# A change to a kernel

A Trainium2 kernel in Tile. Each change is traced through the code before it is run; then its result is given, and at the end why.

## The inputs

From the reference program:

~~~python
D_MODEL = 1024
BATCH = 1
SEQ = 256
DEPTH = 1
D_MIX = D_MODEL
D_CONV = D_MIX // 2
CONV_GROUPS = 8
D_GLA = D_MIX - D_CONV
GLA_HEADS = 4
HEAD_V = D_GLA // GLA_HEADS
HEAD_K = HEAD_V // 2
D_GLA_K = GLA_HEADS * HEAD_K
GATE_RANK = 16
GATE_NORMALIZER = 16.0
CHUNK = 64
D_FF = 2816
CONV_WIDTH = 3
EPS = 1e-6
SPLIT_SIZES = (D_CONV, D_CONV, D_CONV,
               D_GLA_K, D_GLA_K, D_GLA, D_GLA,
               GATE_RANK, GATE_RANK)
D_IN = sum(SPLIT_SIZES)
QBLK = 128
P_DIM = 256
MLA_HEADS = 8
Q_LORA = 256
KV_LORA = 128
NOPE_D = 64
ROPE_D = 32
V_D = 64
ROPE_THETA = 10000.0
ML_HEADS = 4
ML_HD = 128
ML_W = ML_HEADS * ML_HD
CONV_K = 4
MIX_W = MLA_HEADS * V_D + ML_W
IN_W = Q_LORA + KV_LORA + ROPE_D + ML_W + ML_W + ML_HEADS + ML_HEADS
N_GROUPS = 4
EXPERTS_PER_GROUP = 8
N_EXPERTS = N_GROUPS * EXPERTS_PER_GROUP
TOP_K = 2
D_EXPERT = 256
MOE_BLK = 128
_drawn_inputs = setup_inputs
def setup_inputs(seed=0):
    out = dict(first_inputs(seed))
    for name, value in second_inputs(seed + 1).items():
        if name != "x":
            out[name + "_2"] = value
    return out
def setup_inputs(seed=0):
    import zlib
    import numpy as np
    out = dict(_drawn_inputs(seed))
    spreads = {}
    factors = {'gate_bias_fwd': 2.871,
     'gate_bias_bwd': 2.804,
     'q_norm_g_2': 8.0,
     'kv_norm_g_2': 7.984,
     'conv_b_2': 3.882,
     'b_igate_2': 64.0,
     'mh_norm_g_2': 13.791,
     'ml_skip_2': 24.863,
     'b_router_group_2': 64.0,
     'b_router_expert_2': 42.057,
     'norm_ple_g_2': 64.0,
     'norm_ffn_g_2': 6.189}
    for name, (base, spread) in spreads.items():
        noise = np.random.default_rng([zlib.crc32(name.encode()), seed]).standard_normal(out[name].shape)
        drawn = base * np.exp(spread * noise) if base else spread * noise
        out[name] = jnp.asarray(drawn.astype(out[name].dtype))
    for name, factor in factors.items():
        out[name] = (out[name] * factor).astype(out[name].dtype)
    return out
~~~

## The kernel

This version passes the check below. Parts that the changes do not touch are left out, as marked.

~~~python
import math
from contextlib import ExitStack
import numpy as np
import concourse.bass as bass
import concourse.tile as tile
from concourse import mybir
FT = mybir.dt.float32
FR = mybir.dt.float32r
BF = mybir.dt.bfloat16
I32 = mybir.dt.int32
U32 = mybir.dt.uint32
AF = mybir.ActivationFunctionType
OP = mybir.AluOpType
AX = mybir.AxisListType
PSUM = bass.MemoryType.PSUM
T = 256
D = 1024
KT = 8
FF = 22
EPS = 1e-6
LAG = 2
COLS = {}
def _col_layout():
    at = 0
    for name, n in (("g_mix", 8), ("g_mix_post", 8), ("g_ffn", 8), ("g_ffn_post", 8), ("conv_a", 12),
                    ("gate_bias", 4), ("head_norm", 1), ("conv_ffn", 132), ("g_mix2", 8), ("g_q", 2),
                    ("g_kv", 1), ("conv_w", 16), ("conv_b", 4), ("mh_norm", 4), ("ml_skip", 4),
                    ("g_moe", 8), ("g_ple", 8), ("gate_if", 2), ("rope", 4), ("slot", 16)):
        COLS[name] = (at, n)
        at += n
    return at
NCOL = _col_layout()
class Act:
    SETS = {AF.Exp: "natural_log_exp_and_others", AF.Ln: "natural_log_exp_and_others", AF.Silu: "silu_and_others",
            AF.Tanh: "silu_and_others", AF.Sin: "silu_and_others"}
    def __init__(self, tc):
        self.tc, self.eng = tc, tc.nc.scalar
        self.dma_start = self.eng.dma_start
        self.now, self.users, self.load, self.block = None, [], None, None
    def order(self, later, earlier):
        self.tc.add_manual_dep(later, earlier.name, mybir.DependencyInfo(mybir.DependencyClass.NoSync,
                                                                         mybir.DependencyReason.DATA), reason="table set")
    def table(self, name):
        b = self.tc.nc.cur_bb
        if b is not self.block:
            self.block, self.users, self.load = b, [], None
        if name != self.now:
            ld = self.eng.preload_act_table_set(name).ins
            for u in self.users:
                self.order(ld, u)
            self.now, self.users, self.load = name, [], ld
    def activation(self, out, in_, func, **kw):
        name = self.SETS.get(func)
        if name:
            self.table(name)
        i = self.eng.activation(out, in_, func, **kw)
        if name:
            if self.load is not None:
                self.order(i.ins, self.load)
            self.users.append(i.ins)
        return i
class Kern:
    def __init__(self, ctx, tc, I, out, dump=None):
        self.ctx, self.tc, self.I, self.out, self.dump = ctx, tc, I, out, dump
        self.nc = tc.nc
        self.V, self.A, self.PE, self.SP, self.G = self.nc.vector, Act(tc), self.nc.tensor, self.nc.sync, self.nc.gpsimd
    def col(self, name, i=0, rows=slice(None)):
        at, n = COLS[name]
        return self.cols[rows, at + i:at + i + 1]
    def copy_r(self, out, in_, scale=1.0):
        self.A.activation(out, in_, AF.Copy, scale=scale)
    def split(self, hl, src, scale=None):
        if scale is None:
            self.A.activation(hl[:, 0], src, AF.Copy)
            self.V.tensor_tensor(hl[:, 1], src, hl[:, 0].bitcast(FT), op=OP.subtract)
        else:
            self.A.activation(hl[:, 0], src, AF.Copy, scale=scale)
            self.V.scalar_tensor_tensor(hl[:, 1], src, scale, hl[:, 0].bitcast(FT), op0=OP.mult, op1=OP.subtract)
    def mm3(self, ps, wH, wL, xH, xL, first, last):
        mm = self.PE.matmul
        mm(ps, wH, xH, start=first, stop=False, skip_group_check=True)
        mm(ps, wH, xL, start=False, stop=False, skip_group_check=True)
        mm(ps, wL, xH, start=False, stop=last, skip_group_check=True)
    def mm(self, ps, lhsT, rhs, first=True, last=True):
        self.PE.matmul(ps, lhsT, rhs, start=first, stop=last, skip_group_check=True)
    def rsqrt(self, out, src):
        self.A.activation(out, src, AF.Ln, bias=self.epsc[:, 0:1])
        self.A.activation(out, out, AF.Exp, scale=-0.5)
    def acc(self, name="acc"):
        return self.pp.tile([128, 512], FT, name=name, tag="acc", bufs=4)
    def bank(self, name="mm"):
        return self.pp.tile([128, 512], FT, name=name, tag="mm", bufs=4)
    def stream_init(self, raw, hl):
        self.raw_bufs, self.hl_bufs = raw, hl
        self.pages, self.where = [], []
        self.n_load = self.n_prep = self.n_take = 0
        self.raw_t, self.hl_t = {}, {}
    def stream_add(self, dram, n_units):
        for u in range(n_units):
            if u % 2 == 0:
                self.pages.append((dram[u // 2], min(2, n_units - u)))
            self.where.append((len(self.pages) - 1, u % 2))
    def _load(self):
        j = self.n_load
        if j < len(self.pages):
            src, n = self.pages[j]
            t = self.wring.tile([128, 2048], FT, name="raw", tag="raw", bufs=self.raw_bufs)
            self.SP.dma_start(t[:, 0:n * 1024], src[:, 0:n * 1024])
            self.raw_t[j] = t
            self.n_load += 1
    def _prep(self):
# ... lines 112 to 115 left out
        hl = self.wring.tile([128, 2, 1024], FR, name="hl", tag="hl", bufs=self.hl_bufs)
# ... lines 117 to 119 left out
        if i == self.pages[pg][1] - 1:
            del self.raw_t[pg]
            while self.n_load < min(len(self.pages), pg + 1 + self.raw_bufs):
                self._load()
    def take(self):
        u = self.n_take
        while self.n_prep <= u:
            self._prep()
        self.n_take += 1
        return self.hl_t.pop(u)
    def pump(self):
        while self.n_prep < min(self.n_take + self.hl_bufs - 1, len(self.where)):
            self._prep()
    def strips(self, extra=None, bank=None):
        bank = bank or self.bank
        ps = [bank(), bank()]
        for j in range(4):
            w = self.take().rearrange("p a (k n) -> p a k n", k=2)
            for k in range(2):
# ... lines 139 to 141 left out
                for s in range(4):
                    ms = slice(s * 128, (s + 1) * 128)
                    self.mm3(ps[s // 2][:, (s % 2) * T:(s % 2 + 1) * T], w[:, 0, k, ms], w[:, 1, k, ms],
                             self.xH[:, kt], self.xL[:, kt], kt == 0 and s % 2 == 0, kt == KT - 1)
            self.pump()
        return [p.rearrange("p (a t) -> p a t", a=2) for p in ps]
    def rows_product(self, acc, hls, acts, first, last):
        for b in range(4):
            for i, (hl, a) in enumerate(zip(hls, acts)):
                for s in range(2):
                    ms = slice((2 * b + s) * 128, (2 * b + s + 1) * 128)
                    self.mm3(acc[b][:, s * T:(s + 1) * T], hl[:, 0, ms], hl[:, 1, ms], a[:, 0], a[:, 1],
                             first and i == 0 and s == 0, last and i == len(hls) - 1)
    def run(self):
        tc, nc, ctx = self.tc, self.nc, self.ctx
        self.const = ctx.enter_context(tc.tile_pool(name="const", bufs=1))
        self.pp = ctx.enter_context(tc.tile_pool(name="psum", bufs=1, space=PSUM))
        self.wring_cm = tc.tile_pool(name="wring", bufs=1, side="right")
# ... lines 160 to 165 left out
        self.lp = ctx.enter_context(tc.tile_pool(name="long", bufs=1, reuse_waits="tile"))
        with tc.tile_pool(name="b1", bufs=1) as self.b1:
            bm_cm = tc.tile_pool(name="bm", bufs=1)
# ... lines 169 to 178 left out
    def consts(self):
        nc, V, A, G = self.nc, self.V, self.A, self.G
        c = self.const
        jp = self.bm.tile([128, 128], I32, name="jp")
        G.iota(jp, pattern=[[1, 128]], base=0, channel_multiplier=-1)
        self.ident = c.tile([128, 128], FT, name="ident")
        V.tensor_scalar(self.ident, jp, 0, None, op0=OP.is_equal)
        self.ident1 = self.bm.tile([128, 128], FT, name="ident1")
        V.tensor_scalar(self.ident1, self.ident, 1.0, None, op0=OP.add)
        self.upper = c.tile([128, 128], I32, name="upper")
        V.tensor_scalar(self.upper, jp, 0, None, op0=OP.is_gt)
        self.ones = c.tile([128, 128], FT, name="ones")
        G.memset(self.ones, 1.0)
        self.onesh = c.tile([128, 128], FT, name="onesh")
        G.memset(self.onesh, 1.0 / 128)
    def mixer(self, bm_cm):
        nc, V, A, G, PE, SP = self.nc, self.V, self.A, self.G, self.PE, self.SP
        I, b1, c, bm = self.I, self.b1, self.const, self.bm
        mm, mm3, col = self.mm, self.mm3, self.col
        self.cols = c.tile([128, NCOL], FT, name="cols")
        xT = self.xT = c.tile([128, KT, T], FT, name="xT", tag="c8")
        lr_raw = bm.tile([128, KT, 32], FT, name="lr_raw")
        gup = bm.tile([128, 512], FT, name="gup")
# ... lines 202 to 210 left out
        self.onesD = c.tile([128, 128], FT, name="onesD")
        G.memset(self.onesD, 1.0 / D)
        self.epsc = c.tile([128, 2], FT, name="epsc")
        G.memset(self.epsc[:, 0:1], EPS)
        G.memset(self.epsc[:, 1:2], 1.0)
        xHL = self.lp.tile([128, 2, KT, T], FR, name="xHL", tag="hlA")
        sq = b1.tile([128, KT, T], FT, name="sq", tag="w8", bufs=3)
        lrw = bm.tile([128, 2, KT, 32], FR, name="lrw")
# ... lines 219 to 231 left out
        rb = bm.tile([128, T], FT, name="rb")
        rb2 = bm.tile([128, T], FT, name="rb2")
        rb_b2 = rb[:, None, :].to_broadcast([128, 2, T])
        rb2_b2 = rb2[:, None, :].to_broadcast([128, 2, T])
        lrT = bm.tile([128, T], FT, name="lrT")
        V.memset(lrT, 0.0)
        p_lr = self.acc()
        def lr(kt):
            mm3(p_lr[0:32, 0:T], lrw[:, 0, kt], lrw[:, 1, kt], xH[:, kt], xL[:, kt], kt == 0, kt == KT - 1)
# ... lines 241 to 249 left out
        q = bm.tile([128, 2, T], FT, name="q")
        k = bm.tile([128, 2, T], FT, name="k")
# ... lines 252 to 254 left out
        mn = bm.tile([128, 4, T], FT, name="mn", tag="g4", bufs=6)
        e = bm.tile([128, 4, T], FT, name="e", tag="g4", bufs=6)
        cum = bm.tile([128, 4, 2, 128], FT, name="cum", tag="g4", bufs=6)
        cm = bm.tile([128, 4, 2, 128], FT, name="cm", tag="g4", bufs=6)
        ep = bm.tile([128, 4, T], FT, name="ep", tag="g4", bufs=6)
        en = bm.tile([128, 4, T], FT, name="en", tag="g4", bufs=6)
        fac = bm.tile([128, 4], FT, name="fac")
        qd = bm.tile([128, 2, 2, T], FT, name="qd", tag="m4", bufs=5)
        kd = bm.tile([128, 2, 2, T], FT, name="kd", tag="m4", bufs=5)
        for s in range(4):
            src = ppre[s // 2][:, (s % 2) * T:(s % 2 + 1) * T]
            A.activation(e[:, s], src, AF.Abs, bias=col("gate_bias", s))
            V.tensor_scalar(mn[:, s], src, col("gate_bias", s), 0.0, op0=OP.add, op1=OP.min)
        A.activation(e, e, AF.Exp, scale=-1.0)
        A.activation(e, e, AF.Ln, bias=self.epsc[:, 1:2])
# ... lines 270 to 301 left out
        rcol = bm.tile([128, 2], FT, name="rcol")
        v = bm.tile([128, 2, 512], FT, name="v", tag="m4", bufs=5)
# ... lines 304 to 307 left out
        at = bm.tile([128, 2, 2, 2, 128], FT, name="at")
# ... lines 309 to 320 left out
        ktok = bm.tile([128, 4, 128], FT, name="ktok")
# ... lines 322 to 328 left out
        sgo = bm.tile([128, 4, T], FT, name="sgo", tag="m4", bufs=5)
        for g, pg in enumerate(self.strips()):
            V.tensor_tensor(sgo[:, 2 * g:2 * g + 2], pg, rb_b2, op=OP.mult)
        st = bm.tile([128, 4, T], FT, name="st", tag="m4", bufs=5)
# ... lines 333 to 345 left out
        yHL = self.lp.tile([128, 2, KT, T], FR, name="yHL", tag="hlB")
        cvt = lambda n: bm.tile([128, 2, T], FT, name=n, tag="cv", bufs=5)
        def conv_out(i0, u, pb):
            a = cvt("ca")
            for i in range(2):
                A.activation(a[:, i], u[:, i], AF.Copy, scale=col("conv_a", 4 + i0 + i))
                V.scalar_tensor_tensor(a[:, i, 1:], u[:, i, :-1], col("conv_a", i0 + i), a[:, i, 1:], op0=OP.mult,
                                       op1=OP.add)
                V.scalar_tensor_tensor(a[:, i, :-1], u[:, i, 1:], col("conv_a", 8 + i0 + i), a[:, i, :-1], op0=OP.mult,
                                       op1=OP.add)
            V.tensor_tensor(a, a, rb_b2, op=OP.mult)
            V.tensor_tensor(a, pb, a, op=OP.mult)
            self.split(yHL[:, :, i0:i0 + 2], a)
# ... lines 359 to 364 left out
        osq = bm.tile([128, 4, T], FT, name="osq", tag="g4", bufs=6)
        ro = bm.tile([128, 4, T], FT, name="ro", tag="g4", bufs=6)
        ob = bm.tile([128, 4, T], FT, name="ob", tag="g4", bufs=6)
# ... lines 368 to 398 left out
        xHL = self.lp.tile([128, 2, KT, T], FR, name="xHL2", tag="hlA")
# ... lines 400 to 403 left out
    def boundary(self, acc, xT, g_post, g_next, xHL):
        V, A, b1, mm, col = self.V, self.A, self.b1, self.mm, self.col
        sq = b1.tile([128, KT, T], FT, name="sqy", tag="w8", bufs=3)
        y = b1.tile([128, KT, T], FT, name="yg", tag="w8", bufs=3)
# ... lines 408 to 415 left out
        r = b1.tile([128, T], FT, name="rp", tag="rp", bufs=2)
        self.rsqrt(r, ps[:, 0:T])
        rb = r[:, None].to_broadcast([128, 2, T])
        self.sq = b1.tile([128, KT, T], FT, name="sqx", tag="w8", bufs=3)
# ... lines 420 to 427 left out
    def norm_factor(self, out):
        ps = self.bank()
        for kt in range(KT):
            self.mm(ps[:, 0:T], self.onesD, self.sq[:, kt], kt == 0, kt == KT - 1)
        self.rsqrt(out, ps[:, 0:T])
    def feed_forward(self):
        V, A, b1, mm, col, tc = self.V, self.A, self.b1, self.mm, self.col, self.tc
        ff_cm = tc.tile_pool(name="ff", bufs=1, reuse_waits="tile")
        ff = ff_cm.__enter__()
        self.b2c_cm = tc.tile_pool(name="b2c", bufs=1, side="right", reuse_waits="tile")
        self.b2c = self.b2c_cm.__enter__()
        r2 = b1.tile([128, T], FT, name="rn", tag="rp", bufs=2)
        acc = [self.acc() for _ in range(4)]
        NG = FF // 2
        aHL = {}
        for n in range(NG + 1):
            if n < NG:
# ... lines 445 to 448 left out
                u = ff.tile([128, 4, T], FT, name="fu", tag="fu", bufs=2)
                w = ff.tile([128, 4, T], FT, name="fw", tag="fw", bufs=2)
# ... lines 451 to 463 left out
                aHL[n] = ff.tile([128, 2, 2, T], FR, name="aHL", tag="aHL", bufs=3)
                self.split(aHL[n], u[:, 2:4])
            if n:
                a = aHL.pop(n - 1)
                if n == NG:
                    self.rows_product(acc, [self.take(), self.take()], [a[:, :, 0], a[:, :, 1]], False, True)
                    self.pump()
                else:
                    for j in range(2):
                        self.rows_product(acc, [self.take()], [a[:, :, j]], n == 1 and j == 0, False)
                        self.pump()
            if n == 2:
# ... lines 476 to 478 left out
        self.r3 = self.b2c.tile([128, T], FT, name="r3")
        self.x2T = self.xT
        xHL = self.lp.tile([128, 2, KT, T], FR, name="x2HL", tag="hlA")
# ... lines 482 to 485 left out
    def bcast_rows(self, ap, n, rows=128):
        return bass.AP(tensor=ap.tensor, offset=ap.offset, ap=[[0, rows], [1, n]])
    def consts2(self, ff):
        V, A, G, SP, c, b2c, I, col = self.V, self.A, self.G, self.SP, self.const, self.b2c, self.I, self.col
        self.w_m = b2c.tile([128, 3, 4, 128], FT, name="w_m")
        SP.dma_start(self.w_m, I["w_m"])
        self.wr = c.tile([128, KT, 36], FT, name="wr")
        SP.dma_start(self.wr, I["w_r"])
        self.br = c.tile([128, 36], FT, name="br")
        SP.dma_start(self.br, self.bcast_rows(I["b_r"], 36))
        at = COLS["g_moe"][0]
        V.tensor_tensor(self.wr, self.wr, self.cols[:, at:at + KT, None].to_broadcast([128, KT, 36]), op=OP.mult)
        r = slice(64, 128)
        pi_ = ff.tile([128, T], I32, name="pos_i", tag="cv", bufs=3)
        G.dma_start(pi_[r], self.bcast_rows(I["pos"], T, 64))
        cs = self.cs = b2c.tile([128, T], FT, name="cs")
        G.memset(cs[0:64], 1.0)
        ang = ff.tile([128, T], FT, name="ang", tag="cv", bufs=3)
        kk = ff.tile([128, T], FT, name="kk", tag="cv", bufs=3)
# ... lines 505 to 509 left out
        for cc in (6.28125, 0.0019350051879882812, 3.0199159795074593e-07):
            V.scalar_tensor_tensor(ang[r], kk[r], -cc, ang[r], op0=OP.mult, op1=OP.add)
        V.tensor_scalar(ang[r], ang[r], col("rope", 2, r), 3.1415925, op0=OP.add, op1=OP.min)
        V.tensor_scalar(ang[r], ang[r], -3.1415925, None, op0=OP.max)
        A.activation(cs[r], ang[r], AF.Sin)
        V.tensor_scalar(cs[r], cs[r], col("rope", 3, r), None, op0=OP.mult)
        tri = self.tri = b2c.tile([128, 384], FT, name="tri")
# ... lines 517 to 520 left out
        sel = self.sel = b2c.tile([128, 4, 128], FT, name="sel")
# ... lines 522 to 524 left out
        rep = self.rep = b2c.tile([128, 64], FT, name="rep")
# ... lines 526 to 528 left out
        mrow = self.mrow = b2c.tile([128, 128], BF, name="mrow")
        mcol = self.mcol = b2c.tile([128, 2, 512], BF, name="mcol")
# ... lines 531 to 535 left out
        self.rows = b2c.tile([128, 3, T], FT, name="rows")
        G.memset(self.rows, 0.0)
    def block2(self):
        tc, nc, c = self.tc, self.nc, self.const
        V, A, G, PE, SP, I = self.V, self.A, self.G, self.PE, self.SP, self.I
        mm, mm3, col = self.mm, self.mm3, self.col
        lp = self.lp
        b2_cm = tc.tile_pool(name="b2", bufs=1, reuse_waits="tile")
# ... lines 544 to 547 left out
        rr = b2.tile([128, 2, T], FT, name="rr")
        cHL = b2.tile([128, 2, 3, T], FR, name="cHL")
        fz, iz, fe, bb, ur = [b2.tile([128, T], FT, name=n, tag="k1", bufs=5) for n in ("fz", "iz", "fe", "bb", "ur")]
        pHL = b2.tile([128, 2, 2, T], FR, name="pHL")
        xm = b2.tile([128, 4, T + 3], FT, name="xm")
        qT = b2.tile([128, 8, T], FT, name="qT")
        kT = b2.tile([128, 8, T], FT, name="kT")
        first_p = [b2.tile([128, 512], FT, name="p", tag="p", bufs=5)]
        first_pt = [b2.tile([128, 384], FT, name="pt", tag="pt", bufs=3)]
        va = b2.tile([128, 2, 512], FT, name="va")
        first_mx = [b2.tile([128, 2, 4], FT, name="mx", tag="mx", bufs=6)]
        pmi, pcq = self.strips()
        self.norm_factor(r3)
        cc = b2.tile([128, 3, T], FT, name="cc", tag="a4", bufs=2)
        csq = b2.tile([128, 3, T], FT, name="csq", tag="a4", bufs=2)
# ... lines 563 to 584 left out
        V.tensor_tensor(ur[64:128], ur[64:128], cs[64:128], op=OP.mult)
        V.tensor_scalar(fz[g], fz[g], col("gate_if", 1, g), 0.0, op0=OP.add, op1=OP.min)
        V.tensor_tensor_scan(out=bb[g], data0=fz[g], data1=fe[g], initial=0.0, op0=OP.add, op1=OP.subtract)
        V.scalar_tensor_tensor(rows[g, 0], iz[g], col("gate_if", 0, g), bb[g], op0=OP.add, op1=OP.subtract)
# ... lines 589 to 595 left out
        xc = b2.tile([128, 4, T], FT, name="xc")
        sz = b2.tile([128, 4, T], FT, name="sz")
# ... lines 598 to 635 left out
        yHL = lp.tile([128, 2, KT, T], FR, name="yHL2", tag="hlA")
        SC = 1.0 / math.sqrt(96)
        def soft(t, h0):
            n = 4 if t == 0 else 2
            ks = 128 * (t + 1)
            ps = self.bank()
# ... lines 642 to 645 left out
            mx = first_mx.pop() if first_mx else b2.tile([128, 2, 4], FT, name="mx", tag="mx", bufs=6)
            V.tensor_reduce(mx[:, 0, 0:n], pv, axis=AX.X, op=OP.max)
            V.tensor_scalar(mx[:, 0, 0:n], mx[:, 0, 0:n], -SC, None, op0=OP.mult)
            p = first_p.pop() if first_p else b2.tile([128, 512], FT, name="p", tag="p", bufs=5)
# ... lines 650 to 655 left out
        def attend(hp, p0, p1):
            po = self.acc()
            for s in range(2):
# ... lines 659 to 663 left out
                pt = first_pt.pop() if first_pt else b2.tile([128, 384], FT, name="pt", tag="pt", bufs=3)
                if s:
                    A.activation(pt, ps[:, 0:384], AF.Copy)
                else:
                    V.tensor_copy(pt, ps[:, 0:384])
                r = slice(64 * s, 64 * s + 64)
# ... lines 670 to 673 left out
        mq = b2.tile([128, 4, T], FT, name="mq", tag="a4", bufs=2)
        mk = b2.tile([128, 4, T], FT, name="mk", tag="a4", bufs=2)
        mv = b2.tile([128, 2, 4, 129], FT, name="mv")
        G.memset(mv[:, :, :, 128:129], 1.0)
        def ml_qk():
            for n, dst in ((0, mq), (1, mk)):
                for h in range(4):
                    if h % 2 == 0:
                        ps = self.bank()
                    mm(ps[:, (h % 2) * T:(h % 2 + 1) * T], w_m[:, n, h], xc[:, h])
                    if h % 2:
                        A.activation(dst[:, h - 1:h + 1], ps.rearrange("p (a t) -> p a t", a=2), AF.Copy)
            for h in range(4):
                V.tensor_scalar(xc[:, h], xc[:, h], col("ml_skip", h), None, op0=OP.mult)
        gc = b2.tile([128, 2, 2, 4], FT, name="gc")
        def ml_v():
            for t in range(2):
                ps = self.bank()
                for h in range(4):
                    mm(ps[:, h * 128:(h + 1) * 128], xm[:, h, 3 + t * 128:3 + (t + 1) * 128], w_m[:, 2, h])
                A.activation(mv[:, t, :, 0:128], ps.rearrange("p (h e) -> p h e", h=4), AF.Copy)
            pco = self.bank()
            for n, r in ((0, 0), (1, 2)):
                for t in range(2):
                    PE.transpose(pco[:, (2 * n + t) * 128:(2 * n + t + 1) * 128], rows[:, r, t * 128:(t + 1) * 128],
                                 self.ident)
            V.tensor_copy(gc.rearrange("p n t h -> p (n t) h"), pco.rearrange("p (a k) -> p a k", a=4)[:, :, 32:36])
        ams = {}
        def ml_scores(h):
# ... lines 703 to 707 left out
            w = b2.tile([128, 384], FT, name="mw", tag="mw", bufs=2)
# ... lines 709 to 712 left out
            am = ams[h] = b2.tile([128, 384], FT, name="am", tag="am", bufs=3)
            V.scalar_tensor_tensor(am, ps[:, 0:384], 128.0 ** -0.5, w, op0=OP.mult, op1=OP.mult)
        def ml_out(hp):
            pn = [self.bank(), self.bank()]
            dn = b2.tile([128, 4], FT, name="dn", tag="dn", bufs=2)
            st = b2.tile([128, 4, 6], FT, name="bst", tag="bst", bufs=2)
            mv_ = b2.tile([128, 4, 2], FT, name="bmv", tag="bmv", bufs=2)
            vr = b2.tile([128, 4], FT, name="vr", tag="vr", bufs=2)
            hn = b2.tile([128, 2, 2, 128], FT, name="hn", tag="hn", bufs=2)
            for t in range(2):
                for i in range(2):
                    h = 2 * hp + i
                    am = ams[h]
                    parts = [(am[:, 0:128], 0)] if t == 0 else [(am[:, 128:T], 0), (am[:, T:384], 1)]
                    for j, (a, s) in enumerate(parts):
                        mm(pn[t][:, i * 129:(i + 1) * 129], a, mv[:, s, h], j == 0, j == len(parts) - 1)
# ... lines 729 to 752 left out
            o = b2.tile([128, 2, T], FT, name="mo", tag="mo")
# ... lines 754 to 776 left out
        p3 = soft(0, 4)
        attend(1, p0, p2)
        p4, p5 = soft(1, 4), soft(1, 6)
        ml_v()
        ml_scores(0)
        attend(2, p3, p4)
        ml_scores(1)
        attend(3, p3, p5)
        ml_out(0)
        ml_scores(2)
        ml_scores(3)
        ml_out(1)
        b2_cm.__exit__(None, None, None)
        self.ring = self.ctx.enter_context(tc.tile_pool(name="ring", bufs=1, reuse_waits="tile"))
        self.load_pages(1 + self.NR)
        acc = [[self.acc() for n in range(2)] for t in range(2)]
        for t in range(2):
            for kt in range(KT):
                mm(acc[t][kt // 4][:, (kt % 4) * 128:(kt % 4 + 1) * 128], x2T[:, kt, t * 128:(t + 1) * 128], self.ident,
                   kt % 4 == 0, False)
        for kts in [(kt,) for kt in range(5)] + [(5, 6, 7)]:
            hls = [self.take() for _ in kts]
            for t in range(2):
                ts = slice(t * 128, (t + 1) * 128)
                for n in range(2):
                    ns = slice(n * 512, (n + 1) * 512)
                    for hl, kt in zip(hls, kts):
                        mm3(acc[t][n], yHL[:, 0, kt, ts], yHL[:, 1, kt, ts], hl[:, 0, ns], hl[:, 1, ns], False,
                            kt == KT - 1)
            self.pump()
        self.x3_ps = acc
        self.b2c_cm.__exit__(None, None, None)
        self.wring_cm.__exit__(None, None, None)
        if self.dump == "x3":
            x3 = c.tile([128, 2, D], FT, name="x3", tag="c8")
            for t in range(2):
                for n in range(2):
                    V.tensor_copy(x3[:, t, n * 512:(n + 1) * 512], acc[t][n])
            SP.dma_start(self.out, x3)
            return
        self.moe()
    NR, NX = 11, 4
    def page_init(self):
        self.n_page = 0
        self.page2 = self.lp.tile([128, 2, 2048], FT, name="pg2", tag="hlB")
        self.pl = self.page2[:, 0].rearrange("p (t n) -> p t n", t=2)
        self.pT = self.page2[:, 0, 1536:].rearrange("p (k t) -> p k t", k=2)
        self.SP.dma_start(self.pT, self.I["pT"])
        self.todo = [(2 * g + e, j) for g in range(16) for j in range(3) for e in range(2)]
        self.epages = {}
    def page(self, src, dt=FT):
        j = self.n_page % (2 + self.NR + self.NX)
        self.n_page += 1
        if j == 0:
            if dt != FT:
                return self.page(src, dt)
            t = self.page2[:, 1]
        elif j < 1 + self.NR:
            t = self.ring.tile([128, 2048], dt, name="pg", tag=f"pg{j}")
        elif j < 1 + self.NR + self.NX:
            t = self.mp.tile([128, 2048], dt, name="px", tag=f"px{j}")
        else:
            t = self.const.tile([128, 2048], dt, name="pc", tag="c8")
        if src is not None:
            self.SP.dma_start(t, src)
        return t
    def load_pages(self, n):
        while self.todo and self.n_page < n:
            e, j = self.todo.pop(0)
            self.epages[e, j] = self.page(self.I["we"][3 * e + j])
    def rsqrt_col(self, pool, out, x, n):
        V = self.V
        yi = pool.tile([128, n], I32, name="rs_i", tag="rs_i", bufs=2)
        t = pool.tile([128, n], FT, name="rs_t", tag="rs_t", bufs=2)
        V.tensor_scalar(yi, x.bitcast(I32), 1, None, op0=OP.logical_shift_right)
        V.tensor_scalar(yi, yi, -1, 0x5f3759df, op0=OP.mult, op1=OP.add)
        y = yi.bitcast(FT)
        for i in range(3):
            V.tensor_tensor(t, y, y, op=OP.mult)
            V.scalar_tensor_tensor(t, t, -0.5, x, op0=OP.mult, op1=OP.mult)
            V.scalar_tensor_tensor(out, t, 1.5, y, op0=OP.add, op1=OP.mult)
            y = out
    def moe(self):
        tc, nc, c, lp = self.tc, self.nc, self.const, self.lp
        V, A, G, PE, SP, I = self.V, self.A, self.G, self.PE, self.SP, self.I
        mm, mm3, col = self.mm, self.mm3, self.col
        ctx = self.ctx
        mp = self.mp = ctx.enter_context(tc.tile_pool(name="moe", bufs=1, side="right", reuse_waits="tile"))
        pages, load_pages = self.epages, self.load_pages
        load_pages(1 + self.NR + self.NX)
        ic = mp.tile([128, T], FT, name="ic")
        G.iota(ic.rearrange("p (e r) -> p e r", e=4), pattern=[[256, 4], [1, 64]], base=0, channel_multiplier=0,
               allow_small_or_imprecise_dtypes=True)
        ie = mp.tile([128, 32], FT, name="ie")
        G.iota(ie, pattern=[[256, 32]], base=0, channel_multiplier=0, allow_small_or_imprecise_dtypes=True)
        ig = mp.tile([128, 8], FT, name="ig")
        G.iota(ig, pattern=[[1024, 8]], base=0, channel_multiplier=0, allow_small_or_imprecise_dtypes=True)
        rev = mp.tile([128, 32], FT, name="rev")
        G.iota(rev, pattern=[[-1, 32]], base=32, channel_multiplier=0, allow_small_or_imprecise_dtypes=True)
        upb = mp.tile([128, 128], BF, name="upb")
        V.tensor_copy(upb, self.upper)
        onb = mp.tile([128, 128], BF, name="onb")
        V.memset(onb, 1.0)
        x3 = c.tile([128, 2, D], FT, name="x3", tag="c8")
        hr = lp.tile([128, 2, 2, D], FR, name="hr", tag="hlA")
        ss = mp.tile([128, 4], FT, name="ss")
        xt = mp.tile([128, 2, KT, 128], FT, name="x3T", tag="xg", bufs=2)
        lg = mp.tile([128, 2, 36], FT, name="lg")
        rt = [mp.tile([128, 10], FT, name="rt", tag=f"rt{t}") for t in range(2)]
        oh = mp.tile([128, 2, 2, 32], FT, name="oh")
        pk = mp.tile([128, 2, 32], BF, name="pk")
        r4 = mp.tile([128, 2], FT, name="r4")
        for t in range(2):
            for n in range(2):
# ... lines 891 to 893 left out
                sqj = mp.tile([128, 512], FT, name="sqj", tag="gh", bufs=2)
# ... lines 895 to 916 left out
        cw = mp.tile([128, 5, 2], FT, name="cw")
        rk = mp.tile([128, 2, 32], FT, name="rk")
        V.tensor_tensor(rk, prk[:, 0:64].rearrange("p (t e) -> p t e", t=2), ie[:, None].to_broadcast([128, 2, 32]),
                        op=OP.add)
        jo = mp.tile([128, 2, 2, 32], FT, name="jo")
# ... lines 922 to 935 left out
        mxi = mp.tile([128, 1], I32, name="mxi")
        V.tensor_reduce(rt[0][:, 0:1], pmx[:, 0:32], axis=AX.X, op=OP.max)
        V.tensor_copy(mxi, rt[0][:, 0:1])
        cg = mp.tile([128, 2, 2, 8], FT, name="cg")
        load_pages(2 + self.NR + self.NX)
        identR = c.tile([128, 128], FR, name="identR", tag="upper")
        V.tensor_copy(identR, self.ident)
# ... lines 943 to 945 left out
        def gather_prep(b):
            gh = mp.tile([128, 2, T], FR, name="gh", tag="gh", bufs=2)
            for t in range(2):
                c0, c1 = (cg[:, n, t, b:b + 1] if b else cw[:, n, t:t + 1] for n in range(2))
                V.tensor_scalar(gh[:, t], ic, c0, None, op0=OP.is_equal)
                V.scalar_tensor_tensor(gh[:, t], ic, c1, gh[:, t].bitcast(FT), op0=OP.is_equal, op1=OP.add)
            xgs[b] = (gh, mp.tile([128, KT, T], FT, name="xg", tag="xg", bufs=2))
        def gather(b, k2):
            gh, xg = xgs[b]
            ps = self.bank()
            for k in range(2):
                kt = 2 * k2 + k
                ks = slice(kt * 128, (kt + 1) * 128)
                for t in range(2):
                    for s in range(2):
                        mm(ps[:, k * T:(k + 1) * T], hr[:, s, t, ks], gh[:, t], t + s == 0, t + s == 2)
                if k:
                    A.activation(xg[:, kt], ps[:, k * T:(k + 1) * T], AF.Copy, scale=col("g_moe", kt))
                else:
                    V.tensor_scalar(xg[:, kt], ps[:, k * T:(k + 1) * T], col("g_moe", kt), None, op0=OP.mult)
        def scatter_prep(g):
            gt = mp.tile([128, T], FR, name="gt", tag="gt", bufs=2)
            ws = mp.tile([128, 4], FT, name="wsl", tag="wsl", bufs=3)
            pid = col("slot", g)
            V.tensor_scalar(gt, rowb[:, 0], pid, None, op0=OP.is_equal)
            V.scalar_tensor_tensor(gt, rowb[:, 1], pid, gt.bitcast(FT), op0=OP.is_equal, op1=OP.add)
            jk = mp.tile([128, T], FT, name="jk", tag="jkk")
            for n in range(2):
                V.scalar_tensor_tensor(jk, rowb[:, n], pid, rowb[:, 2 + n], op0=OP.is_equal, op1=OP.mult,
                                       accum_out=ws[:, n:n + 1])
            V.tensor_tensor(ws[:, 2:3], ws[:, 0:1], ws[:, 1:2], op=OP.add)
            V.scalar_tensor_tensor(jk, gt.bitcast(FT), 1.0, rowb[:, 4], op0=OP.mult, op1=OP.mult, accum_out=ws[:, 3:4])
            gts[g] = (gt, ws[:, 2:3], ws[:, 3:4])
        ys = {}
        def up(g):
            xg = xgs[g // 2][1]
            ps = self.bank()
            for kt in range(KT):
                for e in range(2):
                    w = pages[2 * g + e, kt // 4].rearrange("p (k n) -> p k n", k=4)
                    s0 = (g % 2) * 128 + 64 * e
                    mm(ps[64 * e:64 * e + 64], xg[:, kt, s0:s0 + 64], w[:, kt % 4], kt == 0, kt == KT - 1)
            return ps
        def glu(g, ps):
            a = mp.tile([128, T], FT, name="ea", tag="ea")
            A.activation(a, ps[:, 0:T], AF.Silu, scale=gts[g][2])
            V.scalar_tensor_tensor(a, ps[:, T:2 * T], gts[g][2], a, op0=OP.mult, op1=OP.mult)
            return a
        def act_t(a):
            ps = self.bank()
            for f in range(2):
                PE.transpose(ps[:, f * 128:(f + 1) * 128], a[:, f * 128:(f + 1) * 128], self.ident)
            at = mp.tile([128, 2, 128], FT, name="eat", tag="eat")
            V.tensor_copy(at, ps[:, 0:T].rearrange("p (f s) -> p f s", f=2))
            return at
        def down(g, at):
            gt, ws = gts[g][:2]
            yh = mp.tile([128, 2, D], FR, name="yh", tag="yh", bufs=1)
            for n in range(2):
                ps = self.bank()
                ns = slice(n * 512, (n + 1) * 512)
                for f in range(2):
                    for e in range(2):
                        w = pages[2 * g + e, 2].rearrange("p (f n) -> p f n", f=2)
                        mm(ps[64 * e:64 * e + 64], at[:, f, 64 * e:64 * e + 64], w[:, f, ns], f == 0, f == 1)
                A.activation(yh[:, 0, ns], ps, AF.Copy, scale=ws)
                V.scalar_tensor_tensor(yh[:, 1, ns], ps, ws, yh[:, 0, ns].bitcast(FT), op0=OP.mult, op1=OP.subtract)
            ys[g] = yh
        def scatter(g):
            gt, yh = gts.pop(g)[0], ys.pop(g)
            for t in range(2):
                for n in range(2):
                    for s in range(2):
                        mm(acc[t][n], gt[:, t * 128:(t + 1) * 128], yh[:, s, n * 512:(n + 1) * 512], False,
                           g == 15 and s == 1)
        gather_prep(0)
        for k2 in range(4):
            gather(0, k2)
        V.tensor_tensor(cg, cw[:, 0:2, :, None].to_broadcast([128, 2, 2, 8]),
                        ig[:, None, None].to_broadcast([128, 2, 2, 8]), op=OP.subtract)
        pu = up(0)
        rowb = mp.tile([128, 5, T], FT, name="rowb", tag="rowb")
        dg = mp.tile([128, 2, 5, 128], FT, name="dg", tag="yh")
        pr = [self.bank(), self.bank()]
        for t in range(2):
            V.tensor_tensor(dg[:, t], self.ident[:, None].to_broadcast([128, 5, 128]),
                            cw[:, :, t, None].to_broadcast([128, 5, 128]), op=OP.mult)
            mm(pr[0], self.ones, dg[:, t, 0:4].rearrange("p n k -> p (n k)"))
            A.activation(rowb[:, 0:4, t * 128:(t + 1) * 128], pr[0].rearrange("p (n k) -> p n k", n=4), AF.Copy)
            if t == 0:
                pr[0] = self.bank()
            mm(pr[1][:, t * 128:(t + 1) * 128], self.ones, dg[:, t, 4])
        A.activation(rowb[:, 4], pr[1][:, 0:T], AF.Copy)
        for t in range(2):
            for n in range(2):
                for s in range(2):
                    mm(acc[t][n], identR, hr[:, s, t, n * 512:(n + 1) * 512], s == 0, False)
        scatter_prep(0)
        for g in range(16):
            b = g // 2 + 1
            if g % 2 == 0 and b < 8:
                gather_prep(b)
            a = glu(g, up(g) if g else pu)
            if g and g != 12:
                scatter(g - 1)
            if b < 8:
                gather(b, 2 * (g % 2))
            at = act_t(a)
            if b < 8:
                gather(b, 2 * (g % 2) + 1)
            down(g, at)
            if g == 11:
                scatter(11)
                self.overflow(acc, hr, cw, rowb, mxi)
            if g < 15:
                scatter_prep(g + 1)
            load_pages(6 * g + 6 + 2 + self.NR + self.NX + (3 if g >= 11 else 0))
        wpg = [self.page(I["wpg"][j]) for j in range(4)]
        scatter(15)
        self.tail(acc, wpg)
    def route(self, t, lg, rt, oh, pk, rev):
        V, mp = self.V, self.mp
        gl = lg[:, 32:36]
        eq = mp.tile([128, 36], FT, name="eq", tag="eq", bufs=2)
        lm = mp.tile([128, 32], FT, name="lm", tag="lm", bufs=2)
        V.tensor_reduce(rt[:, 0:1], gl, axis=AX.X, op=OP.max)
        V.scalar_tensor_tensor(eq[:, 32:36], gl, rt[:, 0:1], rev[:, 0:4], op0=OP.is_equal, op1=OP.mult)
        V.tensor_reduce(rt[:, 9:10], eq[:, 32:36], axis=AX.X, op=OP.max)
        V.tensor_scalar(eq[:, 32:36], eq[:, 32:36], rt[:, 9:10], 1.0, op0=OP.is_equal, op1=OP.subtract)
        V.scalar_tensor_tensor(lm.rearrange("p (g e) -> p g e", g=4), eq[:, 32:36, None].to_broadcast([128, 4, 8]), 1e30,
                               lg[:, 0:32].rearrange("p (g e) -> p g e", g=4), op0=OP.mult, op1=OP.add)
        for n in range(2):
            m = rt[:, 1 + n:2 + n]
            V.tensor_reduce(m, lm, axis=AX.X, op=OP.max)
            V.scalar_tensor_tensor(eq[:, 0:32], lm, m, rev, op0=OP.is_equal, op1=OP.mult)
            V.tensor_reduce(rt[:, 9:10], eq[:, 0:32], axis=AX.X, op=OP.max)
            V.tensor_scalar(oh[:, n], eq[:, 0:32], rt[:, 9:10], None, op0=OP.is_equal)
            if n == 0:
                V.scalar_tensor_tensor(lm, oh[:, 0], -3e30, lm, op0=OP.mult, op1=OP.add)
        V.tensor_tensor(pk, oh[:, 0], oh[:, 1], op=OP.add)
        V.tensor_tensor(rt[:, 3:4], rt[:, 2:3], rt[:, 1:2], op=OP.subtract)
        V.tensor_scalar(rt[:, 4:8], gl, rt[:, 0:1], None, op0=OP.subtract)
    def overflow(self, acc, hr, cw, rowb, mxi):
        tc, nc, mp = self.tc, self.nc, self.mp
        V, A, G, PE, SP, I = self.V, self.A, self.G, self.PE, self.SP, self.I
        mm, col = self.mm, self.col
        NS = 96
        most = nc.values_load(mxi[0:1, 0:1], min_val=0, max_val=T)
        pg = [self.page(None) for _ in range(3)]
        with tc.If(most > 64):
            ids = self.const.tile([128, 2 * NS + 2], FT, name="ids", tag="wr")
            G.iota(ids[:, 0:2 * NS], pattern=[[1, 2 * NS]], base=64, channel_multiplier=0,
                   allow_small_or_imprecise_dtypes=True)
            G.iota(ids[:, 2 * NS:], pattern=[[NS, 2]], base=64, channel_multiplier=1, allow_small_or_imprecise_dtypes=True)
            with tc.For_i(0, 32, 1) as e:
                for j in range(3):
                    SP.dma_start(pg[j], I["we"][bass.ds(e * 3 + j, 1)].rearrange("o p n -> p (o n)"))
                gh = mp.tile([128, 2, 2 * NS], FR, name="gho", tag="gh", bufs=2)
                for t in range(2):
                    V.tensor_scalar(gh[:, t], ids[:, 0:2 * NS], cw[:, 0, t:t + 1], None, op0=OP.is_equal)
                    V.scalar_tensor_tensor(gh[:, t], ids[:, 0:2 * NS], cw[:, 1, t:t + 1], gh[:, t].bitcast(FT),
                                           op0=OP.is_equal, op1=OP.add)
                xg = mp.tile([128, KT, 2 * NS], FT, name="xgo", tag="xg", bufs=2)
                for kt in range(KT):
                    ps = self.bank()
# ... lines 1111 to 1115 left out
                for q in range(2):
# ... lines 1117 to 1120 left out
                    gt = mp.tile([128, T], FR, name="gto", tag="gt", bufs=2)
                    jk = mp.tile([128, T], FT, name="jko", tag="jkk")
                    ws = mp.tile([128, 4], FT, name="wso", tag="wsl", bufs=3)
# ... lines 1124 to 1132 left out
                    a = mp.tile([128, T], FT, name="eao", tag="ea")
# ... lines 1134 to 1138 left out
                    at = mp.tile([128, 2, NS], FT, name="eato", tag="eat")
                    V.tensor_copy(at, pt[:, 0:2 * NS].rearrange("p (f s) -> p f s", f=2))
                    yh = mp.tile([128, 2, D], FR, name="yho", tag="yh", bufs=1)
# ... lines 1142 to 1156 left out
    def tail(self, acc, wpg):
        lp, mp = self.lp, self.mp
        V, A, PE, SP, I = self.V, self.A, self.PE, self.SP, self.I
        gf = mp.tile([128, D], FT, name="gf", tag="xg", bufs=2)
        SP.dma_start(gf, self.bcast_rows(I["g_final"], D))
        hls = []
        for kt in range(KT):
            hl = self.page(None, FR).rearrange("p (a n) -> p a n", a=2)
            self.split(hl, wpg[kt // 2][:, (kt % 2) * 1024:(kt % 2 + 1) * 1024], self.col("g_ple", kt))
            hls.append(hl)
        x4 = self.page(None).rearrange("p (t n) -> p t n", t=2)
        if self.dump == "x4":
            for t in range(2):
                for n in range(2):
                    V.tensor_copy(x4[:, t, n * 512:(n + 1) * 512], acc[t][n])
            SP.dma_start(self.out, x4)
            return
        xHL = lp.tile([128, 2, 2, KT * 128], FR, name="x4HL", tag="hlA")
        sqj = mp.tile([128, 512], FT, name="sqk", tag="gh", bufs=2)
        ss = mp.tile([128, 4], FT, name="ss5")
        r5 = mp.tile([128, 2], FT, name="r5")
        for t in range(2):
            for n in range(2):
                ns = slice(n * 512, (n + 1) * 512)
                V.tensor_copy(x4[:, t, ns], acc[t][n])
                A.activation(sqj, acc[t][n], AF.Square, accum_out=ss[:, 2 * t + n:2 * t + n + 1])
                ps = self.bank()
                for k in range(4):
                    kt = 4 * n + k
                    PE.transpose(ps[:, k * 128:(k + 1) * 128], x4[:, t, kt * 128:(kt + 1) * 128], self.ident)
                self.split(xHL[:, :, t, ns], ps)
            s1 = ss[:, 2 * t:2 * t + 1]
            V.tensor_tensor(s1, s1, ss[:, 2 * t + 1:2 * t + 2], op=OP.add)
            V.tensor_scalar(s1, s1, 4.0 / D, 4 * EPS, op0=OP.mult, op1=OP.add)
            self.rsqrt_col(mp, r5[:, t:t + 1], s1, 1)
        out = mp.tile([128, 2, D], FT, name="fo", tag="yh")
        s6 = mp.tile([128, 4], FT, name="s6")
        r6 = mp.tile([128, 2], FT, name="r6")
        for t in range(2):
            for n in range(2):
                ns = slice(n * 512, (n + 1) * 512)
                ps = self.bank()
                for kt in range(KT):
                    ks = slice(kt * 128, (kt + 1) * 128)
                    self.mm3(ps, xHL[:, 0, t, ks], xHL[:, 1, t, ks], hls[kt][:, 0, ns], hls[kt][:, 1, ns], kt == 0,
                             kt == KT - 1)
                th = mp.tile([128, 512], FT, name="th", tag="gh", bufs=2)
                A.activation(th, ps, AF.Tanh, scale=r5[:, t:t + 1])
                V.scalar_tensor_tensor(th, th, 1.0, self.pl[:, t, ns], op0=OP.add, op1=OP.mult)
                V.tensor_tensor(x4[:, t, ns], x4[:, t, ns], th, op=OP.add)
                A.activation(th, x4[:, t, ns], AF.Square, accum_out=s6[:, 2 * t + n:2 * t + n + 1])
            s1 = s6[:, 2 * t:2 * t + 1]
            V.tensor_tensor(s1, s1, s6[:, 2 * t + 1:2 * t + 2], op=OP.add)
            V.tensor_scalar(s1, s1, 1.0 / D, EPS, op0=OP.mult, op1=OP.add)
            self.rsqrt_col(mp, r6[:, t:t + 1], s1, 1)
            for n in range(2):
                ns = slice(n * 512, (n + 1) * 512)
                V.scalar_tensor_tensor(out[:, t, ns], x4[:, t, ns], r6[:, t:t + 1], gf[:, ns], op0=OP.mult, op1=OP.mult)
                SP.dma_start(self.out[:, t, ns], out[:, t, ns])
def _strip(w, cols):
    k = w.shape[0] // 128
    return w[:, cols].reshape(k, 128, -1).transpose(1, 0, 2)
def _unit(a):
    return np.ascontiguousarray(a).reshape(128, 1024)
def _pages(units):
    assert len(units) % 2 == 0
    u = np.stack(units).reshape(len(units) // 2, 2, 128, 1024).transpose(0, 2, 1, 3)
    return np.ascontiguousarray(u).reshape(len(units) // 2, 128, 2048)
def layout(x):
    f = np.float32
    g = {k: np.asarray(v) for k, v in x.items()}
    A = {}
    A["xT"] = np.ascontiguousarray(g["x"][0].T.reshape(8, 128, T).transpose(1, 0, 2))
    cols = np.zeros((128, NCOL), f)
    def put(name, a):
        at, n = COLS[name]
        a = np.asarray(a, f)
        cols[:a.shape[1], at:at + n] = a.reshape(n, -1).T
# ... lines 1235 to 1251 left out
    at = COLS["gate_if"][0]
    cols[32:36, at] = g["b_igate_2"][0]
    cols[32:36, at + 1] = g["b_fgate_2"][0]
    at = COLS["rope"][0]
    inv = (f(1) / np.power(f(10000.0), np.arange(0, 32, 2, dtype=f) / f(32))).astype(f)
    cols[64:128, at] = np.tile(inv, 4)
# ... lines 1258 to 1262 left out
    at = COLS["slot"][0]
# ... lines 1264 to 1269 left out
    A["w_lr"] = np.ascontiguousarray(_strip(w_in, ar(3072, 3104)))
    up = np.zeros((32, 512), f)
    up[0:16, 0:256] = g["gate_up_fwd"][0]
    up[16:32, 256:512] = g["gate_up_bwd"][0]
    A["gate_up"] = up
    units = []
    def four(w, starts):
        c4 = _strip(w, np.concatenate([ar(at, at + 128) for at in starts]))
        units.extend(_unit(c4[:, 2 * j:2 * j + 2]) for j in range(4))
# ... lines 1279 to 1332 left out
def kernel(**inputs):
# ... lines 1334 to 1337 left out
    aps = {k: nc.dram_tensor("in_" + k, a.shape, mybir.dt.from_np(a.dtype), kind="ExternalInput").ap()
           for k, a in arrays.items()}
    out = nc.dram_tensor("out", (128, 2, D), FT, kind="ExternalOutput").ap()
# ... lines 1341 to 1347 left out
~~~

## The check

Each version is built for the chip and then run in the instruction-level simulator with its race detector on. The run must end, and the outputs must be finite and agree with the reference within bounds. A version can fail by a data race, a semaphore race, a deadlock, NaN or inf, wrong values, a read of memory that it has not written, or a refusal by the build. The simulator fills memory that was never written with NaN and refuses most reads of bytes that still belong to an earlier tile. Tile gives a tile its slot at its first write; tiles of one tag take their slots in the order in which the code first writes them, while other ready work may be reordered; a deadlock over slots is found when the kernel is built.

## Change 1, to the kernel above

~~~diff
--- before.py
+++ after.py
@@ -822,7 +822,10 @@
         self.pl = self.page2[:, 0].rearrange("p (t n) -> p t n", t=2)
         self.pT = self.page2[:, 0, 1536:].rearrange("p (k t) -> p k t", k=2)
         self.SP.dma_start(self.pT, self.I["pT"])
-        self.todo = [(2 * g + e, j) for g in range(16) for j in range(3) for e in range(2)]
+        self.todo = []
+        for g in range(17):
+            self.todo += [(2 * g + e, j) for j in range(2) for e in range(2) if g < 16]
+            self.todo += [(2 * g - 2 + e, 2) for e in range(2) if g]
         self.epages = {}
     def page(self, src, dt=FT):
         j = self.n_page % (2 + self.NR + self.NX)
@@ -1045,21 +1048,25 @@
             b = g // 2 + 1
             if g % 2 == 0 and b < 8:
                 gather_prep(b)
-            a = glu(g, up(g) if g else pu)
+            a = glu(g, pu)
             if g and g != 12:
                 scatter(g - 1)
             if b < 8:
                 gather(b, 2 * (g % 2))
-            at = act_t(a)
-            if b < 8:
                 gather(b, 2 * (g % 2) + 1)
+            if g:
+                at = act_t(a)
+            if g < 15:
+                pu = up(g + 1)
+            if g == 0:
+                at = act_t(a)
             down(g, at)
             if g == 11:
                 scatter(11)
                 self.overflow(acc, hr, cw, rowb, mxi)
             if g < 15:
                 scatter_prep(g + 1)
-            load_pages(6 * g + 6 + 2 + self.NR + self.NX + (3 if g >= 11 else 0))
+            load_pages(min(96, 6 * g + 10) + 2 + self.NR + self.NX + (3 if g >= 11 else 0))
         wpg = [self.page(I["wpg"][j]) for j in range(4)]
         scatter(15)
         self.tail(acc, wpg)
~~~

### Trace

1. The diff, in order.
 - `page_init`: `self.todo` is built in a new order. It touches page numbers, the tags `pg1`..`pg11`, `px12`..`px15` and `c8`, and the hand-managed half `self.page2[:, 1]`.
 - `a = glu(g, pu)`: the PSUM bank of `up` is now always the carried `pu`.
 - Both `gather` calls come before `act_t`. They touch `mm` banks and `xg`.
 - `pu = up(g + 1)` moves into iteration g, after `act_t` (before it at g=0). It touches one `mm` bank, pages and `xgs`.
 - The `load_pages` bound becomes `min(96, 6 * g + 10) + 2 + NR + NX (+3)`, touching the same page slots.

2. Contents of the new list.
 - g=0 gives the four up pages of group 0 at indices 0..3; the second line is empty because of `if g`.
 - g=1 gives up(1) at 4..7 and down(0) at 8, 9. g=2 gives up(2) at 10..13 and down(1) at 14, 15.
 - In general up(g) sits at 6g-2..6g+1 for g≥1 and down(g) at 6g+8, 6g+9. g=15 gives up 88..91 and down(14) 92, 93.
 - g=16 gives only down(15) at 94, 95, through `if g < 16` and `2 * g - 2 + e`. That makes 96 entries, with keys e = 0..31 and j = 0..2, once each.

3. Is every page in `epages` when `up` or `down` looks it up?
 - Before the loop, `load_pages(2 + self.NR + self.NX)` has issued 17 pages, 0..16.
 - Iteration 0 reads 4..9 (up(0) read 0..3 earlier) and iteration 1 reads 10..15. The load ending iteration 0 reaches n_page = 10+17 = 27.
 - Iteration g reads to 6g+9, and iteration g-1 loaded through 6g+20. At g=14, up(15) reads 88..91 and down(14) 92, 93; all were issued by the end of g=12 (step 5). No lookup misses.

4. Is a page slot overwritten too early? Page n takes slot n % 17, so it replaces page n-17.
 - For g≤10 the last page loaded is 6g+26, replacing 6g+9, which down(g) has just read in code order.
 - Slot 0 matters most: `t = self.page2[:, 1]` is one tile, so a write coded before an old read would simply destroy the data.
 - Page 17 is loaded at g=0 over page 0, read by up(0). Page 34 is loaded at g=2 over 17, read by up(3) in g=2. Page 51 is loaded at g=5 over 34, read by up(6) in g=5.
 - Page 68 is loaded at g=7 over 51 (down(7)), and page 85 at g=10 over 68 (down(10)). Each read precedes its overwrite in code, so the dependency is the right way round.

5. Now `overflow`.
 - After g=10, n_page is 87, so `pg = [self.page(None) for _ in range(3)]` takes 87, 88, 89: tags `pg2`, `pg3`, `pg4`. Their old tiles 70, 71, 72 belong to up(12), issued in iteration 11 before `overflow`. The first write inside the branch thus waits only on earlier reads.
 - The load at g=11 goes to min(96,76)+17+3 = 96, issuing n = 90..95 (list entries 87..92). n=90, 91, 92 replace 73, 74, 75, read by up(12) and down(11).
 - n=93, 94, 95 replace 76, 77, 78, which up(13) reads only in iteration 12. Is this a cycle?
 - Their slots are 93%17=8, 9 and 10: pool tags `pg8`..`pg10`, not slot 0. Each is a fresh tile that gets its slot at its first write, so the DMA waits for up(13).
 - up(13) needs pages 76..79, issued before the branch, plus `xgs[6]` and a bank. None depends on 93..95, so the SP DMA is merely held up.
 - At g=12 the remaining n = 96, 97, 98 replace 79, 80, 81: up(13) and down(12), both already coded. The list is then empty at n_page = 99.

6. The tail pages.
 - `wpg` takes 99..102. Of these 102 is slot 0, over page 85, which belongs to up(14) (82..85) and was read at g=13.
 - The FR pages 103..110 use slots 1..8, after old pages 86, the three overflow tiles and 90..93, all read by the end of the loop. `x4` at 111 is slot 9, after 94 (entry 91, up(15)). 111 is not a multiple of 17, so no half of `page2` is hit.

7. Is `xg` complete before the earlier `up`?
 - Even g: up(g+1) uses xgs[g//2], finished before iteration g (for g=0, in the preamble).
 - Odd g: up(g+1) uses xgs[b]. g=1 has b=1, and both `gather(b, 2 * (g % 2))` and `gather(b, 2 * (g % 2) + 1)` now stand above `up`. g=11 does the same with xgs[6], and g=13 with xgs[7].
 - `xg` has two slots. The tile being replaced by `gather_prep(b)` at even g from 2 to 10 is xgs[b-2], last read by up(g-1).
 - During overflow xgs[6] is still needed by up(13), while xgs[5] was last read by up(11). One slot remains for `xgo`, which closes this.

8. PSUM banks: tag `mm` has four.
 - In iteration 5, glu(5) frees pu first. The two gather banks and the transpose bank are each evacuated by code directly after them.
 - up(6) then stays live while `down(5)` uses a bank per n. At most pu, the transpose bank and a down bank are wanted before an evacuation frees one.
 - In the preamble `pu = up(0)` is followed by three `pr` banks, all read before the loop's gathers.
 - PE order cannot lock: the gather matmuls before up(g+1) wait on ACT or Vector reads of earlier banks and on Vector's writes of `gh`, and none of those needs up(g+1).

9. One new lifetime remains. At g=11 the bank of up(12) stays live through `self.overflow(...)` until glu(12).
 - The branch then has three `mm` banks instead of four. The printed loop takes one per kt in the gather and uses a transpose result `pt`; part of its allocation is left out.
 - The printed lines show no need for four banks at once. The `acc` banks already live across the same branch, under a separate tag, so a live PSUM tile across it is ordinary for the dependency tracker.

10. Single-slot tags.
 - `ea`: glu(g) writes, act_t(g) reads, then glu(g+1). At g=0, act_t merely follows up(1).
 - `eat`: act_t(g), down(g), then act_t(g+1). `yh`: scatter(g-1) precedes down(g), and scatter(11) precedes overflow.
 - `gts[g+1]` is made by `scatter_prep(g + 1)` at the end of iteration g, before glu(g+1). up itself does not read `gts`.

11. Numerics.
 - up(g+1) does the same matmuls on the same operands, with kt==0 starting each 64-partition half. The Trainium skill's PSUM page makes the cleared region the bank times the written quadrants, so halves 0-63 and 64-127 do not clear each other.
 - Moving it relative to the scatter matmuls changes no bank they share, since `acc` banks are separate. The order of additions into `acc` is unchanged.
 - At g=15 no `up` is issued, and glu(15) uses the pu from g=14.

12. Weighing. No fault was found. The riskiest access is the early issue of pages 93..95 over up(13)'s weights. It is closed by `t = self.ring.tile([128, 2048], dt, name="pg", tag=f"pg{j}")`, which makes them wait and keeps them off `page2`. The carried bank across the branch leaves a small doubt through its unprinted lines. The forecast is a pass.

Verdict before the run: it passes the check (chance of passing: 88 in 100).

### Result

The version deadlocked.

~~~text
DeadlockException: Deadlock detected!
Tile mm_6059 (needed by I-6034, BassTileConditionalBlock from kernel.py::1102) is waiting for a slot of tag 'mm' (without tag= or offset=, a tile's tag is its name) of pool 'psum' (bufs=4); only 1 of that tag's slots is held (by mm_5977), but this control-flow block can't start until as many are free as its body uses.
Tile pg_6213 (needed by I-6214, InstDMACopy from kernel.py::844) is waiting for a slot of tag 'pg8' of pool 'ring' (bufs=1); all of that tag's slots are held by pg_5833.
Tile pg_6215 (needed by I-6216, InstDMACopy from kernel.py::844) is waiting for a slot of tag 'pg9' of pool 'ring' (bufs=1); all of that tag's slots are held by pg_5835.
Tile pg_6217 (needed by I-6218, InstDMACopy from kernel.py::844) is waiting for a slot of tag 'pg10' of pool 'ring' (bufs=1); all of that tag's slots are held by pg_5837.
Tile pg_6296 (needed by I-6297, InstDMACopy from kernel.py::844) is waiting for a slot of tag 'pg11' of pool 'ring' (bufs=1); all of that tag's slots are held by pg_5839.
Tile px_6298 (needed by I-6299, InstDMACopy from kernel.py::844) is waiting for a slot of tag 'px12' of pool 'moe' (bufs=1); all of that tag's slots are held by px_5841.
Tile px_6300 (needed by I-6301, InstDMACopy from kernel.py::844) is waiting for a slot of tag 'px13' of pool 'moe' (bufs=1); all of that tag's slots are held by px_5928.
Tile px_6469 (needed by I-6470, InstDMACopy from kernel.py::844) is waiting for a slot of tag 'px14' of pool 'moe' (bufs=1); all of that tag's slots are held by px_5930.
Tile px_6471 (needed by I-6472, InstDMACopy from kernel.py::844) is waiting for a slot of tag 'px15' of pool 'moe' (bufs=1); all of that tag's slots are held by px_5932.
Tile pc_6473 (needed by I-6474, InstDMACopy from kernel.py::844) is waiting for a slot of tag 'c8' of pool 'const' (bufs=1); all of that tag's slots are held by pc_5934.
[cut]
~~~

## Trying a fix

The conditional block cannot start: mm_5977 holds one of the four `mm` slots, and the body needs as many free as it uses, so four. By the code, mm_5977 is the bank of `pu = up(g + 1)` at g=11, read only by glu(12) after `self.overflow(...)`. Step 9 saw this bank and dismissed it. The `pg`, `px` and `c8` lines are later loads held up behind it; the message is cut. `up(12)` must follow the branch. That alone fails: overflow's pages 87, 88, 89 replace 70, 71, 72, weights of up(12). So down(11) goes to entries 70, 71 and up(12) to 72..75, and g=10 stops loading at 85. Overflow then takes 85, 86, 87 over 68, 69, 70, all read before it, as in the passing kernel. Other iterations keep the early `up`.

~~~diff
--- before.py
+++ after.py
@@ -827,4 +827,5 @@
             self.todo += [(2 * g + e, j) for j in range(2) for e in range(2) if g < 16]
             self.todo += [(2 * g - 2 + e, 2) for e in range(2) if g]
+        self.todo[70:76] = self.todo[74:76] + self.todo[70:74]
         self.epages = {}
     def page(self, src, dt=FT):
@@ -1057,5 +1058,5 @@
             if g:
                 at = act_t(a)
-            if g < 15:
+            if g < 15 and g != 11:
                 pu = up(g + 1)
             if g == 0:
@@ -1065,7 +1066,8 @@
                 scatter(11)
                 self.overflow(acc, hr, cw, rowb, mxi)
+                pu = up(12)
             if g < 15:
                 scatter_prep(g + 1)
-            load_pages(min(96, 6 * g + 10) + 2 + self.NR + self.NX + (3 if g >= 11 else 0))
+            load_pages(min(96, 6 * g + 10) + 2 + self.NR + self.NX + (3 if g >= 11 else -2 if g == 10 else 0))
         wpg = [self.page(I["wpg"][j]) for j in range(4)]
         scatter(15)
~~~

No `mm` bank is live across the branch, and its three pages have no later reader. Entries 85..92 are loaded as pages 88..95 at the end of g=11, before up(14) needs entry 85 at g=13. Pages 93..95 still wait for up(13), which does not depend on them; the passing kernel has the same kind of early load over up(12). Totals stay at 99 pages before `wpg`. A second, hidden slot fault is the remaining risk. Chance of passing: 88 in 100.

The patched version passed the check.

The run confirms that the four edits together clear the deadlock; none was tested alone, and the patched version was not run on a chip. The patch cures the fault for the check. It gives up the early `up(12)` and loads two pages fewer at g=10.

## Why change 1 failed

The rule that decides the case comes from the message: a control-flow block starts only when as many slots of a tag are free as its body uses, where, as with `mm` here, none of the body's own tiles of that tag holds a slot already. The body takes more than four `mm` tiles in turn, so here that count is all four slots, and a release inside the body comes too late for its start.

`glu(12)` cannot free the bank first: it needs `gts[12]`, whose tiles of the tags `gt`, `wsl` and `jkk` in `scatter_prep(12)` follow the block's `gto`, `wso` and `jko` in tag order, and its own `ea` tile follows the block's `eao`.

Before the change, `up(12)` ran in iteration 12, after the block, so no `mm` bank was carried across it.

On a chip. The build stops while the instructions are being ordered, so no program exists and nothing reaches a chip.

The trace in hindsight. Step 9 reached the exact place and closed it wrongly: "The printed lines show no need for four banks at once." It assumed that banks inside the branch can be recycled around a held one. It also took the `acc` banks as a precedent, though they are another tag. The printed `for kt in range(KT)` with `ps = self.bank()` makes eight `mm` tiles, enough to cycle the whole tag.

Step 10 said `gts[g+1]` is made "before glu(g+1)", but did not note that at g = 11 this lies behind the block.

The DMAs of 93..95 in step 5 are not the fault: they wait for up(13) in the patched version too. They stand in the message because the first write of up(13)'s bank follows the block's `mm` tiles. Step 12 found no fault and ranked these loads above the carried bank, which was the fault. Step 8 counted live banks outside the branch only.

To carry over. When a software-pipelining change carries a pool tile across a Tile conditional block, check whether the block's body cycles the same tag and whether the tile's last reader can run before the block. If the body does not itself use the held tile but uses more slots of the tag than the held tile leaves free, and tile order, or an input that must itself follow the block, ties that reader behind the block, the slots deadlock. When moving the tile's producer behind the block, recheck which buffers the block overwrites.
